# A change to a kernel

A Trainium2 kernel in raw Bass. Each change is traced through the code before it is run; then its result is given, and at the end why.

## The inputs

From the reference program:

~~~python
D_MODEL = 1024
BATCH = 1
SEQ = 512
DEPTH = 1
N_BRANCH = 4
MIX_WIDTH = D_MODEL // N_BRANCH
EPS = 1e-6
Q_BLOCK = 128
A_HEAD_DIM = 64
A_HEADS = MIX_WIDTH // A_HEAD_DIM
IDX_HEADS = 8
IDX_DIM = 32
TOPK_MAX = 256
POOL_WINDOWS = (2, 4, 8, 16)
POOL_GROUPS = len(POOL_WINDOWS)
POOL_GROUP_DIM = MIX_WIDTH // POOL_GROUPS
GMLP_CHUNK = 128
GMLP_GROUPS = 4
GMLP_GROUP_DIM = MIX_WIDTH // GMLP_GROUPS
SB_HEAD_DIM = 64
SB_HEADS = MIX_WIDTH // SB_HEAD_DIM
D_FF = ((8 * D_MODEL + 3 * 256 - 1) // (3 * 256)) * 256
SPLIT_SIZES = (
    MIX_WIDTH, MIX_WIDTH, MIX_WIDTH,
    IDX_HEADS * IDX_DIM,
    IDX_DIM,
    IDX_HEADS,
    MIX_WIDTH,
    MIX_WIDTH, MIX_WIDTH,
    MIX_WIDTH, MIX_WIDTH, MIX_WIDTH,
    N_BRANCH * D_MODEL,
)
D_IN = sum(SPLIT_SIZES)
kernel_name = "hybrid_gated_dsa_pool_gmlp_stickbreak"
_drawn_inputs = setup_inputs
def setup_inputs(seed: int = 0) -> dict:
    key = jax.random.key(seed)
    ks = jax.random.split(key, 17)
    f32 = jnp.float32
    def nrm(k, shape, s):
        return jax.random.normal(k, shape, f32) * s
    return {
        "x": nrm(ks[0], (BATCH, SEQ, D_MODEL), 1.0),
        "mix_norm": 1.0 + nrm(ks[1], (DEPTH, D_MODEL), 0.05),
        "w_in": nrm(ks[2], (DEPTH, D_MODEL, D_IN), D_MODEL ** -0.5),
        "attn_q_norm": 1.0 + nrm(ks[3], (DEPTH, A_HEAD_DIM), 0.05),
        "attn_k_norm": 1.0 + nrm(ks[4], (DEPTH, A_HEAD_DIM), 0.05),
        "pool_w": nrm(ks[5], (DEPTH, POOL_GROUPS, POOL_GROUP_DIM, POOL_GROUP_DIM), POOL_GROUP_DIM ** -0.5),
        "pool_scale": 1.0 + nrm(ks[6], (DEPTH, MIX_WIDTH), 0.05),
        "gmlp_norm": 1.0 + nrm(ks[7], (DEPTH, MIX_WIDTH), 0.05),
        "gmlp_w_s": nrm(ks[8], (DEPTH, GMLP_GROUPS, GMLP_CHUNK, GMLP_CHUNK), GMLP_CHUNK ** -0.5),
        "gmlp_b": 1.0 + nrm(ks[9], (DEPTH, GMLP_GROUPS, GMLP_CHUNK), 0.1),
        "w_branch": nrm(ks[10], (DEPTH, N_BRANCH, MIX_WIDTH, D_MODEL), MIX_WIDTH ** -0.5),
        "w_out": nrm(ks[11], (DEPTH, D_MODEL, D_MODEL), D_MODEL ** -0.5),
        "ffn_norm": 1.0 + nrm(ks[12], (DEPTH, D_MODEL), 0.05),
        "w_ffn_gate": nrm(ks[13], (DEPTH, D_MODEL, D_FF), D_MODEL ** -0.5),
        "w_ffn_up": nrm(ks[14], (DEPTH, D_MODEL, D_FF), D_MODEL ** -0.5),
        "w_ffn_down": nrm(ks[15], (DEPTH, D_FF, D_MODEL), D_FF ** -0.5),
    }
def setup_inputs(seed=0):
    import zlib
    import numpy as np
    out = dict(_drawn_inputs(seed))
    spreads = {}
    factors = {'attn_q_norm': 8.0,
     'attn_k_norm': 8.0,
     'gmlp_norm': 5.109,
     'pool_scale': 3.996,
     'gmlp_b': 2.821,
     'ffn_norm': 3.755}
    for name, (base, spread) in spreads.items():
        noise = np.random.default_rng([zlib.crc32(name.encode()), seed]).standard_normal(out[name].shape)
        drawn = base * np.exp(spread * noise) if base else spread * noise
        out[name] = __import__('jax').numpy.asarray(drawn.astype(out[name].dtype))
    for name, factor in factors.items():
        out[name] = (out[name] * factor).astype(out[name].dtype)
    return out
~~~

## The kernel

This version passes the check below. Parts that the changes do not touch are left out, as marked.

~~~python
from contextlib import ExitStack
import concourse.bass as bass
from concourse import mybir
ALU = mybir.AluOpType
ACT = mybir.ActivationFunctionType
AX = mybir.AxisListType
F32 = mybir.dt.float32
F32R = mybir.dt.float32r
BF16 = mybir.dt.bfloat16
P = 128
EPS = 1e-6
TOPK = 128
# ... lines 13 to 15 left out
HEAD_DIM = 64
# ... lines 17 to 22 left out
def hybrid_layer(nc, x, mix_norm, w_in, attn_q_norm, attn_k_norm, pool_w, pool_scale, gmlp_norm,
                 gmlp_w_s, gmlp_b, w_branch, w_out, ffn_norm, w_ffn_gate, w_ffn_up, w_ffn_down, out):
    _, SEQ, D = x.shape
    N_BRANCH, MIX = w_branch.shape[1:3]
    D_FF = w_ffn_gate.shape[2]
    TT = SEQ // P
    KT = D // P
    MT = MIX // P
    CW = 256
    CT = CW // P
    CHUNK = KT * CW
# ... lines 34 to 58 left out
        for half in range(2):
# ... lines 60 to 65 left out
    MIXER_CHUNKS = len(chunks)
# ... lines 67 to 85 left out
    for kind, _, _, cols, _ in chunks:
# ... lines 87 to 90 left out
    W_COLS = 14 * QUAD
    A11, A12, A22, S3, S2, S1, S4 = range(7)
    def w_at(c):
        if c < MIXER_CHUNKS:
            return c % 2 * CHUNK
        if chunks[c][0] == "ffn":
            return (7 * QUAD, 0)[(c - MIXER_CHUNKS) % 2]
        at = PLAIN[0] if c in PLAIN else max(d for d in down_at if d <= c)
        return (8 * QUAD, 0)[(c - at) % 2]
# ... lines 100 to 104 left out
    with ExitStack() as ctx:
        top = [(nc.sbuf_base + 63) // 64 * 64]
        def place(name, shape, dt=F32, at=None):
            size = 4
            for n in shape[1:]:
                size *= n
            if at is None:
                at = top[0]
                top[0] += (size + 63) // 64 * 64
            return nc.alloc_sbuf_tensor_at(name, shape, dt, offset=at)
        def sem(name):
            return ctx.enter_context(nc.semaphore(name))
        KB = 1024
        VECS = KT + 2 * MT + 2
        NORMS = 2 * TT * HEADS + TT
        X0 = top[0]
        x_sb = place("x_sb", [P, TT, D])
# ... lines 122 to 125 left out
        h_hi = place("h_hi", [P, KT, SEQ], F32R)
        h_lo = place("h_lo", [P, KT, SEQ], F32R)
        raw = place("raw", [P, 2, CHUNK])
        w_lo = place("w_lo", [P, W_COLS], F32R)
# ... lines 130 to 139 left out
        iq_hi = place("iq_hi", [P, 2, SEQ], F32R, at=L0 + 32 * KB)
        iq_lo = place("iq_lo", [P, 2, SEQ], F32R, at=L0 + 36 * KB)
# ... lines 142 to 145 left out
        s4 = place("s4", [P, MT, PW], at=L0 + 12 * KB + 16 * PW)
        s8 = place("s8", [P, 1, PW], at=L0 + 12 * KB + 24 * PW)
        s16 = place("s16", [P, 1, PW], at=L0 + 12 * KB + 28 * PW)
        A0 = L0 + (W_COLS - 2 * CHUNK) * 4
        h2 = place("h2", [P, TT, D], at=A0)
        ffn_gain = place("ffn_gain", [P, D], at=A0 + 16 * KB)
# ... lines 152 to 154 left out
        TWO = top[0]
        two = place("two", [P, 2, SEQ])
        assert A0 + 2 * FF_PART * SEQ * 4 <= top[0]
        w_hi = place("w_hi", [P, W_COLS], F32R)
# ... lines 159 to 164 stand in the diff
        root = place("root", [P, NORMS])
        rstd = place("rstd", [P, NORMS])
        newton = place("newton", [P, NORMS])
        sums = place("sums", [P, 2 * TT])
# ... lines 169 to 171 left out
        T0 = top[0]
# ... lines 173 to 175 left out
        S0 = top[0]
# ... lines 177 to 179 left out
        top[0] = S0 + 8 * KB
# ... lines 181 to 187 left out
        identb = place("identb", [P, P], BF16)
        later = place("later", [P, P], BF16)
        neg_tri = place("neg_tri", [P, P])
        neg_one = place("neg_one", [P, P])
# ... lines 192 to 198 stand in the diff
        gb = place("gb", [P, MT, P])
        pw = place("pw", [P, MT, HEAD_DIM])
        iw = place("iw", [P, TT, IDX_HEADS])
        ramp = place("ramp", [P, MT, PAD])
        window = place("window", [P, MT])
        inv_window = place("inv_window", [P, MT])
# ... lines 205 to 218 left out
        MIXN, PSC, GMN, QN, KN = 0, KT, KT + MT, KT + 2 * MT, KT + 2 * MT + 1
        bank = [ctx.enter_context(nc.psum_tensor(f"bank{i}", [P, 512], F32)) for i in range(8)]
# ... lines 221 to 224 left out
        def raw_quad(c, j, kk):
            return raw[:, c % 2, :].rearrange("p (kk k j c) -> p kk k j c", kk=2, k=KT // 2, j=CT)[:, kk, :, j, :]
        def quad(w, c, s, n=1):
            at = w_at(c) + s * QUAD
# ... lines 229 to 231 left out
            i = c - part_at[part]
            return part * PAIRS[0] + i // 2, i % 2
        names = """raw0 raw1 hi_ready lo_ready acc_chunks filled taken0 taken1
# ... lines 235 to 241 stand in the diff
            o_hi_ready o_lo_ready sb_filled softplus_ready stick_ready stick_hi_ready stick_lo_ready
            tail_filled beta_ready sb_out
            bias_ready logits_filled biased_ready prob_summed prob_ready prob_turned
# ... lines 245 to 249 left out
        S = {n: sem(n) for n in names}
        taken = [S["taken0"], S["taken1"]]
        raw_ready = [S["raw0"], S["raw1"]]
        x_ready = [S["x0"], S["x1s"], S["x2"], S["x3"]]
        hi_ready, lo_ready, filled = S["hi_ready"], S["lo_ready"], S["filled"]
# ... lines 255 to 257 left out
        IDX_SLOT = 2
        def split_early(c):
            return IDX_SLOT <= c - 2 < IDX_SLOT + 4
# ... lines 261 to 265 left out
        def wait_used(eng, c):
            kind, _, _, _, what = chunks[c]
            if kind == "ffn":
                eng.wait_ge(S["product_done"], 7 * (wino_index[c] + 1))
            elif kind != "acc":
                eng.wait_ge(filled, fill_at[c + 1])
            elif what[3]:
                eng.wait_ge(S["acc_filled"], TT * (what[0] + 1))
            else:
# ... lines 275 to 281 stand in the diff
                if c >= 2:
# ... lines 283 to 296 stand in the diff
                    for block_, part in enumerate((iq_hi, iq_lo, iq_hi)):
                        for q in range(4):
                            sp.dma_start(iq_stack[32 * block_:32 * block_ + 32, q::4, :].bitcast(F32),
                                         part[32 * q:32 * q + 32, :, :].bitcast(F32))\
                                .then_inc(S["iq_stacked"], 16)
                if c == 26:
                    sp.wait_ge(S["o_lo_ready"], O_DONE[2])
                    sp.wait_ge(S["logits_filled"], HEADS * TT)
                    sp.dma_start(x_sb[:, :, :], x[0].rearrange("(t p) d -> p t d", p=P)).then_inc(S["x_back"], 16)
            sp.wait_ge(S["mg_lo_ready"], KT)
            sp.dma_start(ffn_gain[:, :], ffn_norm[0:1, :].broadcast_to([P, D])).then_inc(S["gain_in"], 16)
            for c in range(MIXER_CHUNKS, NC):
                load(c)
            for tile in range(2 * TT):
                half, t = tile // TT, tile % TT
                sp.wait_ge(S["x1_taken"], 4 * TT + tile + 1)
                sp.dma_start(out[0, t * P:(t + 1) * P, half * HALF:(half + 1) * HALF],
                             x_sb[:, t, half * HALF:(half + 1) * HALF]).then_inc(S["stored"], 16)
            sp.wait_ge(S["stored"], 16 * 2 * TT)
        @block.gpsimd
        def _(pool):
            steps = [0]
            def link(ins):
                steps[0] += 1
                ins.then_inc(S["pool_step"], 1)
                pool.wait_ge(S["pool_step"], steps[0])
            def zero_rows(done, rows_of):
                for x in range(2):
                    pool.memset(rows_of(slice(64 - 64 * x, 128 - 64 * x), x).bitcast(F32), 0.0)\
                        .then_inc(S["rows_zeroed"], 1)
                    pool.wait_ge(S["rows_zeroed"], done + x + 1)
# ... lines 328 to 333 stand in the diff
            link(pool.memset(later[:, :], 0.0))
            pool.affine_select(out=later[:, :], in_=later[:, :], compare_op=ALU.is_gt, fill=MASKED, base=0,
                               pattern=[[1, P]], channel_multiplier=-1).then_inc(S["const_made"], 1)
            pool.memset(neg_one[:, :], -1.0).then_inc(S["const_made"], 1)
            link(pool.memset(neg_tri[:, :], -1.0))
            pool.affine_select(out=neg_tri[:, :], in_=neg_tri[:, :], compare_op=ALU.is_ge, fill=0.0, base=0,
                               pattern=[[-1, P]], channel_multiplier=1).then_inc(S["const_made"], 1)
            link(pool.memset(causal[:, :], 0.0))
# ... lines 342 to 384 left out
        def _(act):
            nact = nc.scalar
            steps = [0]
            def link(ins):
                steps[0] += 1
                ins.then_inc(S["act_step"], 1)
                act.wait_ge(S["act_step"], steps[0])
            def split(c):
                n = chunks[c][2] * chunks[c][3]
                act.wait_ge(raw_ready[c % 2], 16 * (c // 2 + 1))
                if before_at(c) is not None:
                    wait_used(act, before_at(c))
                nact.activation(w_hi[:, w_at(c):w_at(c) + n], raw[:, c % 2, 0:n], ACT.Copy).then_inc(hi_ready, 1)
            roots = [0]
            def take_root(at):
                roots[0] += 1
# ... lines 401 to 421 stand in the diff
                    for rows in (slice(0, 64), slice(64, 128)) if queries else (own,):
                        ins = nact.activation((q_stack if queries else k_stack)[rows, heads(x), :], src[own], ACT.Copy,
                                              scale=scale)
                ins.then_inc(S["q_hi_ready" if queries else "k_hi_ready"], 1)
            def evac(c):
# ... lines 427 to 433 stand in the diff
                    if what == "ik":
                        for q in range(2):
                            nact.activation(ik_stack[32 * q:32 * q + 32, :], b[0:32, :], ACT.Copy)
                        nact.activation(ikw[32:64, :], b[32:64, :], ACT.Copy).then_inc(S["ik_hi_ready"], 1)
                        continue
                    wide = b[:, :]
                    toks = b[:, :].rearrange("p (t c) -> p t c", t=2)
                    if what == "iq":
                        nact.activation(iq_hi[:, j, :], wide, ACT.Copy).then_inc(S["iq_hi_ready"], 1)
                        continue
                    if what in ("aq", "ak"):
                        ins = nact.activation(qk[:, int(what == "ak"), 2 * j:2 * j + 2, :], toks, ACT.Copy)
# ... lines 446 to 458 left out
                    else:
                        _, m, q = what
# ... lines 461 to 466 left out
            def indexer(b):
                for h in range(IDX_HEADS):
                    n = IDX_HEADS * (b - 1) + h
                    act.wait_ge(S["idx_filled"], n + 1)
                    if n >= 4:
                        act.wait_ge(S["relu_used"], n - 3)
                    w = P * (b + 1)
                    nact.activation(relu[:, n % 4, 0:w], bank[2 + n % 4][:, 0:w], ACT.Relu).then_inc(S["relu_ready"], 1)
            def turned_qk(which):
                for pair in range(2):
# ... lines 477 to 479 left out
                    nact.activation((qT, kT)[which][:, pair, :], bank[2 + 2 * which + pair][:, :], ACT.Copy,
                                    scale=vcol[:, v:v + 1]).then_inc(S["qk_evac"], 1)
            def softplus(h):
                if h == 0:
                    act.wait_ge(S["relu_used"], 3 * IDX_HEADS)
# ... lines 485 to 492 left out
            def stick_high(h):
                for i, (a, z) in enumerate(((0, 512), (512, 1024), (1024, 1280))):
                    act.wait_ge(S["stick_ready"], 3 * h + i + 1)
                    nact.activation(stick_hi[:, a:z], stick_buf[:, a:z], ACT.Copy).then_inc(S["stick_hi_ready"], 1)
# ... lines 497 to 515 left out
            def turned_prob(b):
                w = P * (b + 1)
                for h in range(HEADS):
# ... lines 519 to 521 left out
                    nact.activation(probT[:, h, 0:w], bank[2 + h][:, 0:w], ACT.Copy).then_inc(S["probT_ready"], 1)
            def out_parts(filled_sem, count, branch, b0, scale):
                for i in range(MT):
                    act.wait_ge(filled_sem, count)
                    s = {} if scale is None else {"scale": vcol[:, scale + i:scale + i + 1]}
                    nact.activation(o_hi[:, O_SET[branch], i, :], bank[b0 + i][:, :], ACT.Copy, **s)\
                        .then_inc(S["o_hi_ready"], 1)
            def slot(c):
                if IDX_SLOT <= c < IDX_SLOT + 3:
                    indexer(c - IDX_SLOT + 1)
                if c == 1:
                    act.wait_ge(S["ws_turned"], 1)
# ... lines 534 to 539 stand in the diff
                    take_root(slice(0, NORMS))
                if c == 7:
                    turned_qk(0)
                    turned_qk(1)
                    act.wait_ge(S["mixed_ready"], 1)
                    for i in range(MT):
                        nact.activation(o_hi[:, O_SET[0], i, :], mixed[:, i, :], ACT.Copy).then_inc(S["o_hi_ready"], 1)
                if c == 9:
                    out_parts(S["pool_filled"], 1, 1, 6, PSC)
                if D_SLOT <= c < D_SLOT + HEADS + 2:
                    k = c - D_SLOT
                    if k == 0:
                        nact.preload_act_table_set("natural_log_exp_and_others")
                    if k >= 2 and chunks[c][0] == "proj":
                        stick_out(k - 2)
                    if 1 <= k <= HEADS:
                        breaking(k - 1)
                    if k < HEADS:
                        softplus(k)
                        stick_high(k)
                if A_SLOT <= c <= A_SLOT + 2 * TT:
                    b, odd = (c - A_SLOT) // 2, (c - A_SLOT) % 2
                    if odd:
                        turned_prob(b)
                    elif b < TT:
                        soft_max(b)
                    else:
# ... lines 567 to 573 stand in the diff
                if split_early(c + 2):
                    split(c + 2)
                if c == D_SLOT + HEADS + 1:
                    act.wait_ge(S["sb_filled"], HEADS)
                    for queries, src in ((True, qT), (False, kT)):
                        stack_high(queries, src, lambda x: slice(x, HEADS, 2), 1.0)
                if chunks[c][0] == "proj" and chunks[c][4] == N_BRANCH - 1:
                    for d in range(KT):
                        act.wait_ge(S["proj_added"], (N_BRANCH - 2) * KT + d + 1)
                        nact.activation(h_hi[:, d, :], merged[:, d, :], ACT.Copy).then_inc(S["mg_hi_ready"], 1)
                slot(c)
            def h2_high(t):
                for half in range(2):
                    act.wait_ge(S["h2_turned"], 2 * t + half + 1)
# ... lines 588 to 591 left out
            def h2_copy(t):
                for half in range(2):
                    act.wait_ge(S["h2_lo_ready"], 2 * t + half + 1)
# ... lines 595 to 598 left out
            def square(a):
                t, half = a % TT, a // TT
                act.wait_ge(S["x1_taken"], a + 1)
                if a >= 2:
                    act.wait_ge(S["squares_summed"], a + 1)
                nact.activation(two[:, a % 2, :], x_sb[:, t, half * HALF:(half + 1) * HALF], ACT.Square,
                                accum_out=sums[:, a:a + 1]).then_inc(S["squares_summed"], 1)
# ... lines 606 to 624 left out
            def wino_split(c, step):
                m = wino_index[c]
                if step == 0:
                    act.wait_ge(raw_ready[c % 2], 16 * (c // 2 + 1))
                    wait_used(act, before_at(c))
                    nact.activation(quad(w_hi, c, A11, 2), raw[:, c % 2, :].rearrange("p (k c) -> p k c", c=CW)[:, :, 0:P],
                                    ACT.Copy).then_inc(S["quad_hi_ready"], 1)
# ... lines 632 to 667 left out
            for c in range(WINO[0], NC):
# ... lines 669 to 678 left out
                nact.activation(f0[:, T1ST], first[:, T1ST], ACT.Copy).then_inc(S["c11_seeded"], 1)
# ... lines 680 to 683 left out
                nact.activation(seventh[:, up, :], last[:, T1ST], ACT.Copy).then_inc(S["seventh_copied"], 1)
# ... lines 685 to 689 left out
                nact.activation(f0[:, T2ND], first[:, T1ST], ACT.Copy).then_inc(S["c12_seeded"], 1)
# ... lines 691 to 700 left out
        def _(dve):
            vec = nc.vector
            steps = [0]
            def link(ins):
                steps[0] += 1
                ins.then_inc(S["dve_step"], 1)
                dve.wait_ge(S["dve_step"], steps[0])
            def split(c):
                n = chunks[c][2] * chunks[c][3]
                dve.wait_ge(hi_ready, c + 1)
                at = slice(w_at(c), w_at(c) + n)
                vec.tensor_tensor(w_lo[:, at], raw[:, c % 2, 0:n], w_hi[:, at].bitcast(F32), ALU.subtract)\
                    .then_inc(lo_ready, 1)
            def split_half(c, second):
# ... lines 715 to 717 left out
                dve.wait_ge(hi_ready, c + 1)
                ins = vec.tensor_tensor(w_lo[:, at], raw[:, c % 2, part], w_hi[:, at].bitcast(F32), ALU.subtract)
                ins.then_inc(lo_ready if second else S["dve_step"], 1)
                steps[0] += not second
            roots = [0]
            def inverse_root(at):
                roots[0] += 1
                dve.wait_ge(S["root_ready"], roots[0])
                a, v, r, w = newton[:, at], stat[:, at], rstd[:, at], root[:, at]
                link(vec.reciprocal(r, w))
                link(vec.tensor_tensor(a, r, r, ALU.mult))
                link(vec.tensor_tensor(a, a, v, ALU.mult))
# ... lines 730 to 752 stand in the diff
                vec.tensor_copy(tri_r[:, :], neg_tri[:, :]).then_inc(S["signs_ready"], 1)
                dve.wait_ge(S["corr_made"], 1)
                link(vec.reciprocal(ramp[:, :, :], ramp[:, :, :]))
                for i in range(MT):
                    link(vec.tensor_scalar(ramp[:, i, :], ramp[:, i, :], window[:, i:i + 1], None, ALU.mult))
            def stack_low(queries, src, heads, low, scale):
                for x in range(2):
                    own, other = slice(64 * x, 64 * x + 64), slice(64 - 64 * x, 128 - 64 * x)
                    if queries:
                        ins = vec.scalar_tensor_tensor(out=low(own, x), in0=src[own], scalar=scale,
                                                       in1=q_stack[own, heads(x), :].bitcast(F32),
                                                       op0=ALU.mult, op1=ALU.subtract)
                    else:
                        ins = vec.tensor_tensor(k_stack[other, heads(x), :], src[own],
                                                k_stack[own, heads(x), :].bitcast(F32), ALU.subtract)
                return ins
            def indexer(b):
                w = P * (b + 1)
                acc = score[:, score_at[b]:score_at[b] + w]
                for h in range(IDX_HEADS):
                    n = IDX_HEADS * (b - 1) + h
                    dve.wait_ge(S["relu_ready"], n + 1)
                    if h > 0:
                        dve.wait_ge(S["relu_used"], n)
                    vec.scalar_tensor_tensor(out=acc, in0=relu[:, n % 4, 0:w], scalar=iw[:, b, h:h + 1],
                                             in1=causal[:, SEQ - w:SEQ] if h == 0 else acc,
                                             op0=ALU.mult, op1=ALU.add).then_inc(S["relu_used"], 1)
                dve.wait_ge(S["relu_used"], IDX_HEADS * b)
            def take_top(b, rounds, last=False):
# ... lines 782 to 786 left out
                if last:
                    vec.tensor_scalar(acc, acc, BETWEEN, MASKED, ALU.is_gt, ALU.mult).then_inc(S["bias_ready"], 1)
            def norm_sums():
# ... lines 790 to 800 left out
                vec.tensor_scalar(stat[:, 32:NORMS], mv[:, :, 1], EPS, None, ALU.add).then_inc(S["var_ready"], 1)
            def norm_scale():
                inverse_root(slice(0, NORMS))
                link(vec.tensor_scalar(rstd[:, 0:16], rstd[:, 0:16], SCALE, None, ALU.mult))
                for which in range(2):
                    v = qk[:, which].rearrange("p t (h e) -> p (t h) e", h=HEADS)
                    r = rstd[:, 16 * which:16 * which + 16].unsqueeze(2).broadcast_to([P, 16, HEAD_DIM])
                    vec.tensor_tensor(v, v, r, ALU.mult).then_inc(S["qk_scaled"], 1)
# ... lines 809 to 826 left out
            def pool_means():
# ... lines 828 to 832 left out
                for g, (s, i, up) in enumerate(tiles):
                    r = slice(64 * up, 64 * up + 64)
                    last = vec.scalar_tensor_tensor(out=s[r, i, PAD:PW], in0=s[r, i, PAD:PW],
# ... lines 836 to 838 left out
            def out_parts(branch, b0, scale):
                for i in range(MT):
# ... lines 841 to 843 left out
                    if scale is None:
                        ins = vec.tensor_tensor(lo, bank[b0 + i][:, :], hi, ALU.subtract)
                    else:
                        ins = vec.scalar_tensor_tensor(out=lo, in0=bank[b0 + i][:, :],
# ... lines 848 to 892 left out
            def slot(c):
                if c == 0:
                    constants()
                if IDX_SLOT <= c < IDX_SLOT + 3:
                    if c == IDX_SLOT:
                        dve.wait_ge(S["iw_ready"], 1)
                        dve.wait_ge(S["const_made"], 6)
                    indexer(c - IDX_SLOT + 1)
                if c == 4:
                    wait_chunk_taken(dve, 3)
                    norm_sums()
                if c == 5:
                    norm_scale()
                if c == 7:
                    gate_mixed()
                if c == 8:
                    pool_means()
                if c == 9:
                    out_parts(1, 6, PSC)
                if D_SLOT <= c < D_SLOT + HEADS + 2:
                    k = c - D_SLOT
                    if k >= 2:
                        stick_out(k - 2)
                    if k <= HEADS:
                        top_rounds(c)
                    if k < HEADS:
                        stick(k)
                        stick_low(k)
                    if k == HEADS + 1:
                        dve.wait_ge(S["q_hi_ready"], MT + 1)
                        stack_low(True, qT, lambda x: slice(x, HEADS, 2), lambda own, x: q_lo[own, x:HEADS:2, :], 1.0)
                        dve.wait_ge(S["k_hi_ready"], MT + 1)
                        stack_low(False, kT, lambda x: slice(x, HEADS, 2), None, 1.0).then_inc(S["stacks_ready"], 1)
                if A_SLOT <= c <= A_SLOT + 2 * TT:
                    b, odd = (c - A_SLOT) // 2, (c - A_SLOT) % 2
                    if not odd and b < TT:
                        biased(b)
                        normalised(b)
                    elif not odd:
                        out_parts(3, 6, None)
            def merged_low(d):
                dve.wait_ge(S["mg_hi_ready"], d + 1)
                vec.tensor_tensor(h_lo[:, d, :], merged[:, d, :], h_hi[:, d, :].bitcast(F32), ALU.subtract)\
# ... lines 936 to 942 stand in the diff
                    vec.tensor_tensor(ik_stack[64:96, :], bank[0][0:32, :], ik_stack[0:32, :].bitcast(F32),
                                      ALU.subtract).then_inc(taken[0], 1)
                if what == "iq":
# ... lines 946 to 952 stand in the diff
                if what in ("sq", "sk"):
                    for j in range(MT):
                        dve.wait_ge(S["q_hi_ready" if what == "sq" else "k_hi_ready"], j + 1)
                        b = (fill_at[c] + j) % 2
                        stack_low(what == "sq", bank[b], lambda x: 2 * j + x,
# ... lines 958 to 960 left out
                if split_early(c + 2):
                    split(c + 2)
                if kind == "proj":
                    for d in range(KT):
# ... lines 965 to 967 left out
                        dve.wait_ge(filled, f + 1)
# ... lines 969 to 981 left out
                if kind == "acc" and what[0] == 0 and what[3]:
                    for t in range(TT):
# ... lines 984 to 988 left out
                        vec.tensor_tensor(v, v, acc_bank(a)[:, :], ALU.add).then_inc(S["x1_taken"], 1)
                slot(c)
            def h2_low(t):
                for half in range(2):
                    dve.wait_ge(S["h2_hi_ready"], 2 * t + half + 1)
# ... lines 994 to 999 left out
            dve.wait_ge(S["squares_summed"], 2 + TT)
            link(vec.tensor_scalar(stat[:, 0:TT], sums[:, 0:TT], 1.0 / D, EPS, ALU.mult, ALU.add))
            dve.wait_ge(S["gain_in"], 16)
            def add_half(t):
                dve.wait_ge(S["acc_filled"], TT + t + 1)
                v = x_sb[:, t, HALF:D]
                vec.tensor_tensor(v, v, acc_bank(TT + t)[:, :], ALU.add).then_inc(S["x1_taken"], 1)
            def variance(t):
                dve.wait_ge(S["squares_summed"], 2 + TT + t + 1)
                vec.scalar_tensor_tensor(out=stat[:, t:t + 1], in0=sums[:, TT + t:TT + t + 1], scalar=1.0 / D,
                                         in1=stat[:, t:t + 1], op0=ALU.mult, op1=ALU.add).then_inc(S["var_ready"], 1)
            def scaled(t):
                vec.scalar_tensor_tensor(out=h2[:, t, :], in0=x_sb[:, t, :], scalar=rstd[:, t:t + 1],
                                         in1=ffn_gain[:, :], op0=ALU.mult, op1=ALU.mult)\
                    .then_inc(S["h2_scaled"], 1)
# ... lines 1015 to 1034 left out
            def block_sums():
# ... lines 1036 to 1038 left out
                for t in (0, 1):
                    last = vec.tensor_tensor(t_sum[:, T1, :, t * P:(t + 1) * P], turned(t, 0), b11[:, :, t * P:(t + 1) * P],
# ... lines 1041 to 1043 left out
                for t in (0, 1):
                    last = vec.tensor_tensor(t_sum[:, T2, :, t * P:(t + 1) * P], turned(t, 1),
# ... lines 1046 to 1111 left out
            for c in range(WINO[0], NC):
                if chunks[c][0] == "acc":
                    sums_ahead(c + 1)
                    split_ahead(c + 1, 0, 1, 2, 3)
                    group, _, _, last = chunks[c][4]
# ... lines 1117 to 1126 left out
                f0, f1, first, _ = wino_bank[up]
# ... lines 1128 to 1156 left out
        def _(pe):
            mm = nc.tensor.matmul
            def three(dst, l_hi, l_lo, r_hi, r_lo, start, stop):
                mm(dst, l_hi, r_hi, start=start, stop=False)
                mm(dst, l_hi, r_lo, start=False, stop=False)
                return mm(dst, l_lo, r_hi, start=False, stop=stop)
# ... lines 1163 to 1166 left out
            def rows_chunk(c, cols, bank_of):
                for j in range(cols // P):
# ... lines 1169 to 1173 left out
                    last.then_inc(filled, 1)
            def toks_chunk(c, f0, wait_bank, between):
                for j in range(2):
# ... lines 1177 to 1185 left out
                    last.then_inc(filled, 1)
            def proj_chunk(c, m):
                pe.wait_ge(S["o_lo_ready"], O_DONE[m])
                for d in range(KT):
# ... lines 1190 to 1194 left out
                    last.then_inc(filled, 1)
            def acc_chunk(c, l_hi, l_lo):
                _, _, nk, _, (group, k0, first, last_) = chunks[c]
                for k in range(nk):
# ... lines 1199 to 1207 left out
                    for t in range(TT):
# ... lines 1209 to 1212 left out
                        w = slice(w_at(c) + k * HALF, w_at(c) + (k + 1) * HALF)
                        end = last_ and k == nk - 1
                        ins = three(acc_bank(a)[:, :], l_hi[:, k0 + k, rows], l_lo[:, k0 + k, rows],
                                    w_hi[:, w], w_lo[:, w], first and k == 0, end)
                        if end:
                            ins.then_inc(S["acc_filled"], 1)
# ... lines 1219 to 1249 stand in the diff
                w = P * (b + 1)
                for h in heads:
                    n = IDX_HEADS * (b - 1) + h
                    if n >= 4:
                        pe.wait_ge(S["relu_ready"], n - 3)
                    mm(bank[2 + n % 4][:, 0:w], iq_stack[0:96, h, b * P:(b + 1) * P], ik_stack[0:96, 0:w],
                       start=True, stop=True).then_inc(S["idx_filled"], 1)
            def turn_qk(which):
                pe.wait_ge(S["qk_scaled"], which + 1)
                pe.wait_ge(S["relu_ready"], 3 * IDX_HEADS)
# ... lines 1260 to 1339 left out
            def slot(c):
                if c == 1:
                    pe.wait_ge(S["tril_made"], 1)
# ... lines 1343 to 1349 stand in the diff
                                                   ikw[32:32 + IDX_HEADS, t * P:(t + 1) * P],
                                                   ident[32:32 + IDX_HEADS, 32:32 + IDX_HEADS])
                    last.then_inc(S["iw_turned"], 1)
                if IDX_SLOT <= c < IDX_SLOT + 3:
                    indexer(c - IDX_SLOT + 1, range(0, 4))
                if c == 5:
                    pe.wait_ge(S["iw_ready"], 1)
                    pe.wait_ge(S["ws_ready"], 1)
                if c == 7:
                    mix_chunks()
                    turn_qk(0)
                    turn_qk(1)
                if c == 9:
                    pool_map()
                if D_SLOT <= c < D_SLOT + HEADS + 2:
                    k = c - D_SLOT
                    if k == 0:
# ... lines 1367 to 1371 left out
                        pe.wait_ge(S["relu_ready"], 3 * IDX_HEADS)
# ... lines 1373 to 1393 left out
                            attn_logits(b)
            def between(c, step):
                if IDX_SLOT <= c - 1 < IDX_SLOT + 3 and step <= 2:
# ... lines 1397 to 1402 stand in the diff
                    rows_chunk(c, cols, lambda j: take_bank(fill_at[c] + j))
                elif kind == "toks":
                    toks_chunk(c, fill_at[c], lambda j: take_bank(fill_at[c] + j), lambda step: between(c, step))
                elif kind == "proj":
                    proj_chunk(c, what)
                else:
                    acc_chunk(c, h_hi, h_lo)
                slot(c)
# ... lines 1411 to 1421 left out
            for pair in range(0, TT, 2):
                for c in range(MIXER_CHUNKS - 2, MIXER_CHUNKS):
                    k0 = chunks[c][4][1]
                    pe.wait_ge(hi_ready, c + 1)
                    pe.wait_ge(lo_ready, c + 1)
# ... lines 1427 to 1443 left out
            pe.wait_ge(hi_ready, first + 1)
            pe.wait_ge(lo_ready, first + 1)
            for half in range(2):
                cols = slice(half * SEQ // 2, (half + 1) * SEQ // 2)
                pe.wait_ge(S["h2_lo_ready"], TT * (half + 1))
# ... lines 1449 to 1468 left out
            def wino_chunk(c):
                m = wino_index[c]
                _, up = pair_of(c)
# ... lines 1472 to 1538 left out
~~~

## The check

Each version is built for the chip and then run in the instruction-level simulator with its race detector on. The run must end, and the outputs must be finite and agree with the reference within bounds. A version can fail by a data race, a semaphore race, a deadlock, NaN or inf, wrong values, a read of memory that it has not written, or a refusal by the build. The simulator fills memory that was never written with NaN and refuses most reads of bytes that still belong to an earlier tile.

## Change 1, to the kernel above

~~~diff
--- before.py
+++ after.py
@@ -159,6 +159,7 @@
         top[0] -= (W_COLS - 2 * CHUNK) * 4
         qT = place("qT", [P, MT, SEQ])
         kT = place("kT", [P, MT, SEQ])
+        AV = top[0]
         av = place("av", [P, TT, MIX])
         ident = place("ident", [P, P])
         stat = place("stat", [P, NORMS])
@@ -192,7 +193,8 @@
         tri_r = place("tri_r", [P, P], F32R)
         one_r = place("one_r", [P, P], F32R)
         causal = place("causal", [P, SEQ])
-        vrow = place("vrow", [VECS, P])
+        vrow = place("vrow", [KT, P])
+        vrow2 = place("vrow2", [VECS - KT, P], at=AV)
         vcol = place("vcol", [P, VECS])
         ws = place("ws", [P, 4, P], at=S0 + 12 * KB)
         wsT = place("wsT", [P, 4, P])
@@ -235,7 +237,7 @@
             x0 x1s x2 x3 vec_in ws_in gb_in pw_in gain_in x_back const_made corr_made tril_made
             squares_summed var_ready root_ready dve_step pool_step act_step
             rstd_ready h_scaled h_last_scaled h_turned h_hi_ready h_lo_ready vec_turned ws_ready ws_turned
-            iw_turned iw_ready ik_hi_ready iq_hi_ready iq_stacked idx_filled relu_ready relu_used
+            iw_turned iw_ready mix_in second_hi second_lo ik_hi_ready iq_hi_ready iq_stacked idx_filled relu_ready relu_used
             signs_ready q_hi_ready k_hi_ready stacks_ready rows_zeroed
             qk_scaled qk_turned qk_evac
             v_normed mix_filled mixed_ready windows_summed pooled_ready pool_filled
@@ -275,7 +277,7 @@
                 eng.wait_ge(S["acc_chunks"], sum(k[0] == "acc" and not k[4][3] for k in chunks[:c + 1]))
         @block.sync
         def _(sp):
-            for t in range(TT):
+            def load_x(t):
                 sp.dma_start(x_sb[:, t, :], x[0, t * P:(t + 1) * P, :]).then_inc(x_ready[t], 16)
             def load(c):
                 _, src, nk, cols, _ = chunks[c]
@@ -283,14 +285,13 @@
                     sp.wait_ge(lo_ready, c - 1)
                 dst = raw[:, c % 2, 0:nk * cols].rearrange("p (k c) -> p k c", c=cols)
                 sp.dma_start(dst, src).then_inc(raw_ready[c % 2], 16)
+            load_x(0)
+            load_x(1)
             load(0)
-            sp.dma_start(vrow[0:KT, :], mix_norm[0].rearrange("(k p) -> k p", p=P)).then_inc(S["vec_in"], 16)
-            sp.dma_start(vrow[PSC:PSC + MT, :], pool_scale[0].rearrange("(k p) -> k p", p=P)).then_inc(S["vec_in"], 16)
-            sp.dma_start(vrow[GMN:GMN + MT, :], gmlp_norm[0].rearrange("(k p) -> k p", p=P)).then_inc(S["vec_in"], 16)
-            for r, g in ((QN, attn_q_norm), (KN, attn_k_norm)):
-                for j in range(2):
-                    sp.dma_start(vrow[r:r + 1, j * HEAD_DIM:(j + 1) * HEAD_DIM], g).then_inc(S["vec_in"], 16)
-            for c in range(1, MIXER_CHUNKS):
+            load(1)
+            load_x(2)
+            load_x(3)
+            for c in range(2, MIXER_CHUNKS):
                 load(c)
                 if c == 4:
                     wait_chunk_taken(sp, 1)
@@ -328,6 +329,14 @@
             link(pool.memset(ident[:, :], 0.0))
             pool.affine_select(out=ident[:, :], in_=ident[:, :], compare_op=ALU.not_equal, fill=1.0, base=0,
                                pattern=[[-1, P]], channel_multiplier=1).then_inc(S["const_made"], 1)
+            pool.dma_start(vrow[0:KT, :], mix_norm[0].rearrange("(k p) -> k p", p=P)).then_inc(S["mix_in"], 16)
+            pool.dma_start(vrow2[PSC - KT:PSC - KT + MT, :], pool_scale[0].rearrange("(k p) -> k p", p=P))\
+                .then_inc(S["vec_in"], 16)
+            pool.dma_start(vrow2[GMN - KT:GMN - KT + MT, :], gmlp_norm[0].rearrange("(k p) -> k p", p=P))\
+                .then_inc(S["vec_in"], 16)
+            for r, g in ((QN, attn_q_norm), (KN, attn_k_norm)):
+                for j in range(2):
+                    pool.dma_start(vrow2[r - KT:r - KT + 1, j * HEAD_DIM:(j + 1) * HEAD_DIM], g).then_inc(S["vec_in"], 16)
             link(pool.memset(identb[:, :], 0.0))
             pool.affine_select(out=identb[:, :], in_=identb[:, :], compare_op=ALU.not_equal, fill=1.0, base=0,
                                pattern=[[-1, P]], channel_multiplier=1).then_inc(S["const_made"], 1)
@@ -401,21 +410,36 @@
                 act.wait_ge(S["var_ready"], roots[0])
                 nact.activation(root[:, at], stat[:, at], ACT.Sqrt).then_inc(S["root_ready"], 1)
             nact.preload_act_table_set("sqrt_and_others")
-            for t in (0, 2):
+            def squares_of(t):
                 act.wait_ge(x_ready[t], 16)
                 nact.activation(act_junk[:, t // 2, :], x_sb[:, t, :], ACT.Square, accum_out=stat[:, t:t + 1])\
                     .then_inc(S["squares_summed"], 1)
-            take_root(slice(0, TT))
+            def scaled(t):
+                act.wait_ge(S["rstd_ready"], t // 2 + 1)
+                nact.activation(x_sb[:, t, :], x_sb[:, t, :], ACT.Copy, scale=rstd[:, t:t + 1])\
+                    .then_inc(S["h_last_scaled"], 1)
+            def h_high(half):
+                cols = slice(half * SEQ // 2, (half + 1) * SEQ // 2)
+                for k in range(KT):
+                    n = half * KT + k
+                    act.wait_ge(S["h_turned"], n + 1)
+                    nact.activation(h_hi[:, k, cols], bank[3 + n % 5][:, 0:SEQ // 2], ACT.Copy,
+                                    scale=vcol[:, MIXN + k:MIXN + k + 1]).then_inc(S["h_hi_ready"], 1)
+            squares_of(0)
+            take_root(slice(0, 2))
             split(0)
-            act.wait_ge(S["rstd_ready"], 1)
-            nact.activation(x_sb[:, TT - 1, :], x_sb[:, TT - 1, :], ACT.Copy, scale=rstd[:, TT - 1:TT])\
-                .then_inc(S["h_last_scaled"], 1)
+            scaled(1)
             act.wait_ge(S["vec_turned"], 1)
-            link(nact.activation(vcol[:, :], bank[1][:, 0:VECS], ACT.Copy))
-            for k in range(KT):
-                act.wait_ge(S["h_turned"], k + 1)
-                nact.activation(h_hi[:, k, :], bank[2 + k % 6][:, :], ACT.Copy, scale=vcol[:, MIXN + k:MIXN + k + 1])\
-                    .then_inc(S["h_hi_ready"], 1)
+            link(nact.activation(vcol[:, 0:KT], bank[2][:, 0:KT], ACT.Copy))
+            h_high(0)
+            act.wait_ge(raw_ready[1], 16)
+            for half, ready in ((0, S["second_hi"]), (1, hi_ready)):
+                at = slice(half * CHUNK // 2, (half + 1) * CHUNK // 2)
+                nact.activation(w_hi[:, w_at(1) + at.start:w_at(1) + at.stop], raw[:, 1, at], ACT.Copy).then_inc(ready, 1)
+            squares_of(2)
+            take_root(slice(2, 4))
+            scaled(3)
+            h_high(1)
             def stack_high(queries, src, heads, scale):
                 for x in range(2):
                     own = slice(64 * x, 64 * x + 64)
@@ -427,7 +451,7 @@
                 kind, _, _, _, what = chunks[c]
                 for f in range(fill_at[c], fill_at[c + 1]):
                     j = f - fill_at[c]
-                    b = bank[f % 2]
+                    b = bank[2] if (what, j) == ("iq", 1) else bank[f % 2]
                     if f == fill_at[c + 1] - 1 and D_SLOT + 2 <= c < D_SLOT + HEADS + 2:
                         stick_out(c - D_SLOT - 2)
                     act.wait_ge(filled, f + 1)
@@ -534,6 +558,7 @@
                     nact.activation(wsT[:, :, :], bank[7][:, :].rearrange("p (g t) -> p g t", g=4), ACT.Copy)\
                         .then_inc(S["ws_ready"], 1)
                     act.wait_ge(S["iw_turned"], 1)
+                    link(nact.activation(vcol[:, KT:VECS], bank[6][:, 2 * P:2 * P + VECS - KT], ACT.Copy))
                     nact.activation(iw[:, :, :], bank[6][:, 0:TT * IDX_HEADS].rearrange("p (t h) -> p t h", t=TT),
                                     ACT.Copy).then_inc(S["iw_ready"], 1)
                 if c == 5:
@@ -567,7 +592,7 @@
                         wait_used(act, PROJ_AT[0])
                         out_parts(S["attn_out"], TT, 3, 6, None)
             for c in range(MIXER_CHUNKS):
-                if c + 1 < MIXER_CHUNKS and not split_early(c + 1):
+                if 1 < c + 1 < MIXER_CHUNKS and not split_early(c + 1):
                     split(c + 1)
                 if chunks[c][0] in ("rows", "toks"):
                     evac(c)
@@ -730,23 +755,38 @@
                 link(vec.tensor_scalar(a, a, -0.5, 1.5, ALU.mult, ALU.add))
                 vec.tensor_tensor(r, r, a, ALU.mult).then_inc(S["rstd_ready"], 1)
                 dve.wait_ge(S["rstd_ready"], roots[0])
-            for t in (1, 3):
+            def squares_of(t):
                 dve.wait_ge(x_ready[t], 16)
                 link(vec.tensor_tensor_reduce(out=dve_junk[:, t // 2, :], in0=x_sb[:, t, :], in1=x_sb[:, t, :],
                                               scale=1.0, scalar=0.0, op0=ALU.mult, op1=ALU.add,
                                               accum_out=stat[:, t:t + 1]))
-            dve.wait_ge(S["squares_summed"], 2)
-            vec.tensor_scalar(stat[:, 0:TT], stat[:, 0:TT], 1.0 / D, EPS, ALU.mult, ALU.add).then_inc(S["var_ready"], 1)
-            inverse_root(slice(0, TT))
-            for t in range(TT - 1):
+            def normed(half):
+                ts, t = slice(2 * half, 2 * half + 2), 2 * half
+                dve.wait_ge(S["squares_summed"], half + 1)
+                vec.tensor_scalar(stat[:, ts], stat[:, ts], 1.0 / D, EPS, ALU.mult, ALU.add).then_inc(S["var_ready"], 1)
+                inverse_root(ts)
                 vec.tensor_scalar(x_sb[:, t, :], x_sb[:, t, :], rstd[:, t:t + 1], None, ALU.mult)\
                     .then_inc(S["h_scaled"], 1)
+            def h_low(half):
+                cols = slice(half * SEQ // 2, (half + 1) * SEQ // 2)
+                for k in range(KT):
+                    n = half * KT + k
+                    dve.wait_ge(S["h_hi_ready"], n + 1)
+                    vec.scalar_tensor_tensor(out=h_lo[:, k, cols], in0=bank[3 + n % 5][:, 0:SEQ // 2],
+                                             scalar=vcol[:, MIXN + k:MIXN + k + 1], in1=h_hi[:, k, cols].bitcast(F32),
+                                             op0=ALU.mult, op1=ALU.subtract).then_inc(S["h_lo_ready"], 1)
+            squares_of(1)
+            normed(0)
             split(0)
-            for k in range(KT):
-                dve.wait_ge(S["h_hi_ready"], k + 1)
-                vec.scalar_tensor_tensor(out=h_lo[:, k, :], in0=bank[2 + k % 6][:, :],
-                                         scalar=vcol[:, MIXN + k:MIXN + k + 1], in1=h_hi[:, k, :].bitcast(F32),
-                                         op0=ALU.mult, op1=ALU.subtract).then_inc(S["h_lo_ready"], 1)
+            h_low(0)
+            for half, high, low in ((0, S["second_hi"], S["second_lo"]), (1, hi_ready, lo_ready)):
+                at = slice(half * CHUNK // 2, (half + 1) * CHUNK // 2)
+                to = slice(w_at(1) + at.start, w_at(1) + at.stop)
+                dve.wait_ge(high, 1 + half)
+                vec.tensor_tensor(w_lo[:, to], raw[:, 1, at], w_hi[:, to].bitcast(F32), ALU.subtract).then_inc(low, 1)
+            squares_of(3)
+            normed(1)
+            h_low(1)
             def constants():
                 dve.wait_ge(S["const_made"], 5)
                 vec.tensor_copy(one_r[:, :], neg_one[:, :])
@@ -936,7 +976,7 @@
                     .then_inc(S["mg_lo_ready"], 1)
             for c in range(MIXER_CHUNKS):
                 kind, _, _, _, what = chunks[c]
-                if c + 1 < MIXER_CHUNKS and kind != "proj" and not split_early(c + 1):
+                if 1 < c + 1 < MIXER_CHUNKS and kind != "proj" and not split_early(c + 1):
                     split(c + 1)
                 if what == "ik":
                     dve.wait_ge(S["ik_hi_ready"], 1)
@@ -946,7 +986,7 @@
                     for j in range(MT):
                         dve.wait_ge(S["iq_hi_ready"], j + 1)
                         b = (fill_at[c] + j) % 2
-                        vec.tensor_tensor(iq_lo[:, j, :], bank[b][:, :], iq_hi[:, j, :].bitcast(F32),
+                        vec.tensor_tensor(iq_lo[:, j, :], bank[2 if j else b][:, :], iq_hi[:, j, :].bitcast(F32),
                                           ALU.subtract).then_inc(taken[b], 1)
                 if what == "sq":
                     dve.wait_ge(S["o_lo_ready"], O_DONE[0])
@@ -1219,31 +1259,53 @@
                 if not last_:
                     ins.then_inc(S["acc_chunks"], 1)
             pe.wait_ge(S["const_made"], 1)
-            pe.wait_ge(S["vec_in"], 16 * 7)
-            nc.tensor.transpose(bank[1][:, 0:VECS], vrow[:, :], ident[0:VECS, 0:VECS]).then_inc(S["vec_turned"], 1)
-            def turn_h(k):
-                if k >= 6:
-                    pe.wait_ge(S["h_lo_ready"], k - 5)
-                for t in range(TT):
-                    if k == 0 and t < TT - 1:
-                        pe.wait_ge(S["h_scaled"], t + 1)
-                    elif k == 0:
-                        pe.wait_ge(S["h_last_scaled"], 1)
-                    last = nc.tensor.transpose(bank[2 + k % 6][:, t * P:(t + 1) * P], x_sb[:, t, k * P:(k + 1) * P],
-                                               ident[:, :])
+            for _ in range(58):
+                nc.tensor.transpose(bank[0][:, 0:P], ident[:, :], ident[:, :])
+            pe.wait_ge(S["mix_in"], 16)
+            nc.tensor.transpose(bank[2][:, 0:KT], vrow[:, :], ident[0:KT, 0:KT]).then_inc(S["vec_turned"], 1)
+            def turn_h(half, k):
+                n = half * KT + k
+                if n >= 5:
+                    pe.wait_ge(S["h_lo_ready"], n - 4)
+                for i, scaled in ((0, S["h_scaled"]), (1, S["h_last_scaled"])):
+                    if k == 0:
+                        pe.wait_ge(scaled, half + 1)
+                    last = nc.tensor.transpose(bank[3 + n % 5][:, i * P:(i + 1) * P],
+                                               x_sb[:, 2 * half + i, k * P:(k + 1) * P], ident[:, :])
                 last.then_inc(S["h_turned"], 1)
-            for k in range(6):
-                turn_h(k)
-            pe.wait_ge(hi_ready, 1)
-            pe.wait_ge(lo_ready, 1)
-            for k in range(KT):
-                if k + 6 < KT:
-                    turn_h(k + 6)
-                pe.wait_ge(S["h_lo_ready"], k + 1)
-                w = slice(k * P, (k + 1) * P)
-                last = three(bank[0][:, :], w_hi[:, w], w_lo[:, w], h_hi[:, k, :], h_lo[:, k, :],
-                             k == 0, k == KT - 1)
-            last.then_inc(filled, 1)
+            def first_chunks():
+                for k in range(5):
+                    turn_h(0, k)
+                pe.wait_ge(hi_ready, 1)
+                pe.wait_ge(lo_ready, 1)
+                for half in range(2):
+                    cols = slice(half * SEQ // 2, (half + 1) * SEQ // 2)
+                    for k in range(KT):
+                        pe.wait_ge(S["h_lo_ready"], half * KT + k + 1)
+                        if k + 5 < KT:
+                            turn_h(half, k + 5)
+                        w = slice(w_at(0) + k * P, w_at(0) + (k + 1) * P)
+                        last = three(bank[0][:, cols], w_hi[:, w], w_lo[:, w], h_hi[:, k, cols], h_lo[:, k, cols],
+                                     k == 0, k == KT - 1)
+                    if half:
+                        last.then_inc(filled, 1)
+                    for j in range(MT):
+                        for k in range(KT):
+                            if half == 0 and j == 0 and k == 0:
+                                pe.wait_ge(S["second_hi"], 1)
+                                pe.wait_ge(S["second_lo"], 1)
+                            elif half == 0 and j == 0 and k == KT // 2:
+                                pe.wait_ge(hi_ready, 2)
+                                pe.wait_ge(lo_ready, 2)
+                            w = slice(w_at(1) + k * CW + j * P, w_at(1) + k * CW + (j + 1) * P)
+                            last = three(bank[1 + j][:, cols], w_hi[:, w], w_lo[:, w], h_hi[:, k, cols], h_lo[:, k, cols],
+                                         k == 0, k == KT - 1)
+                            if (half, j, k) == (0, 1, 4):
+                                for d in range(5):
+                                    turn_h(1, d)
+                        if half:
+                            last.then_inc(filled, 1)
+            first_chunks()
             def indexer(b, heads):
                 if b == 1 and heads[0] == 0:
                     pe.wait_ge(S["iq_stacked"], 16 * 12)
@@ -1343,7 +1405,9 @@
                     for g in range(4):
                         last = nc.tensor.transpose(bank[7][:, g * P:(g + 1) * P], ws[:, g, :], ident[:, :])
                     last.then_inc(S["ws_turned"], 1)
-                    pe.wait_ge(S["h_lo_ready"], KT)
+                    pe.wait_ge(S["h_lo_ready"], 2 * KT)
+                    pe.wait_ge(S["vec_in"], 16 * 6)
+                    nc.tensor.transpose(bank[6][:, 2 * P:2 * P + VECS - KT], vrow2[:, :], ident[0:VECS - KT, 0:VECS - KT])
                     wait_chunk_taken(pe, 0)
                     for t in range(TT):
                         last = nc.tensor.transpose(bank[6][:, t * IDX_HEADS:(t + 1) * IDX_HEADS],
@@ -1397,6 +1461,9 @@
                     indexer(c - IDX_SLOT, range(2 + 2 * step, 4 + 2 * step))
             for c in range(1, MIXER_CHUNKS - 2):
                 kind, _, _, cols, what = chunks[c]
+                if c == 1:
+                    slot(c)
+                    continue
                 pe.wait_ge(hi_ready, c + 1)
                 pe.wait_ge(lo_ready, c + 1)
                 if kind == "rows":
~~~

### Trace

1. Hunks in order.
   - Placement: `AV` names the offset of `av`. `vrow` shrinks to `[KT, P]`, and `vrow2` `[VECS - KT, P]` is laid over `av`.
   - Semaphores: `mix_in`, `second_hi`, `second_lo` are added.
   - SP: the order becomes x0, x1, chunk 0, chunk 1, x2, x3. The loop starts at 2.
   - Pool: seven small DMAs, one on `mix_in` and six on `vec_in`.
   - ACT: squares, roots, scaling and `h_hi` in two halves; chunk 1 split in two halves; iq j=1 read from bank 2; the rest of `vcol` read from bank 6; no `split(1)` in the loop.
   - DVE: the mirror of ACT.
   - PE: 58 transposes into bank 0, `vrow` into bank 2, h tiles in banks 3 to 7, chunks 0 and 1 computed together in banks 0, 1, 2. Slot 1 transposes `vrow2` into bank 6, and c == 1 skips its matmuls.

2. Constants: KT=8, MT=2, TT=4, SEQ=512, VECS=8+4+2=14. So `vrow` is [8,128] and `vrow2` is [6,128]. PSC=8, GMN=10, QN=12, KN=13 give `vrow2` rows 0-1, 2-3, 4 and 5, and both 64-column halves of rows 4 and 5 are written. The DMA count is 2+4=6, which matches `pe.wait_ge(S["vec_in"], 16 * 6)`. `mix_in` reaches 16 from one DMA. Every read row is written.

3. Can `vrow2` meet `av` data? It needs 512 bytes of the 4096 per partition. Its reader is the slot 1 transpose. The `av` evacuation waits on a `filled` value from a later matmul on the same engine, and the Trainium skill's TensorE page says that matmuls start and complete in program order. The DMAs landed before the transpose. No earlier printed write touches `av`.

4. Root counters. ACT `squares_of(0)` gives `squares_summed` 1. DVE squares x1 under `link`, waits for 1, raises `var_ready` to 1, and `take_root(slice(0, 2))` raises `root_ready` to 1. `rstd_ready` 1 releases `scaled(1)` since 1//2+1=1. The second round uses 2 throughout, with 3//2+1=2. The later NORMS root takes index 3 on both engines, and `var_ready` is then 3. The FFN wait `2 + TT` still holds, because ACT still gives two early increments.
   In-place scaling: DVE overwrites x0 after ACT's square (`squares_summed`), and ACT overwrites x1 after DVE's linked reduce. Tiles 2 and 3 follow the same pattern. The `stat` and `rstd` columns are disjoint between halves.

5. PSUM rotation of h tiles, n = 8*half + k, bank 3 + n%5.
   - n=0..4 use banks 3..7 with no wait.
   - n=5 waits `h_lo_ready` 1, which frees tile 0 in bank 3.
   - n=8 waits 4 and takes bank 6, last used by n=3.
   - n=12 waits 8 and takes bank 5; n=15 waits 11 and takes bank 3, last used by n=10.
   DVE reads each bank only after `h_hi_ready` n+1, so ACT and DVE never read one bank together, and DVE's increment covers both readers. Writes cover columns 0:256, exactly what is read.

6. Is there a cycle? PE at half 0, k=0 waits `h_lo_ready` 1, then turns n=5, and so on to n=7. ACT thus finishes `h_high(0)` and reaches chunk 1, which needs only `raw_ready[1]` 16. DVE finishes `h_low(0)`, then takes `second_hi` 1 and `hi_ready` 2. Neither needs PE beyond n=7. At (0,1,4) PE waits `h_scaled` 2 and `h_last_scaled` 2. DVE reaches `normed(1)` after its chunk 1 halves, and ACT reaches `squares_of(2)` after its own, so both arrive. In half 1, k=0 waits 9, produced from tile n=8 already turned; n=13 needs 9. The last trip waits 16. No cycle.

7. Chunk 1 weights: CHUNK=2048, halves of 1024, k*256 for k=0..3 in the first. PE waits `second_hi`/`second_lo` at j=0,k=0 and `hi_ready`/`lo_ready` 2 at k=4. `w_at(1)`=2048 is clear of chunk 0's 1024 columns. The `1 < c + 1` guard removes only `split(1)`, so `hi_ready` and `lo_ready` still count chunks. SP `load(3)` waits `lo_ready` 2, which DVE's second subtract raises; VectorE is strict FIFO, and that subtract itself waited for ACT's reads.

8. Accumulation flags. In bank 0, half 0 opens at k=0 and closes at k=7 on columns 0:256; half 1 reopens for 256:512. The skill's PSUM page says that a starting matmul clears bits of the whole bank but not data. Group one is already complete, so it keeps its sums. Banks 1 and 2 behave alike, and interleaved turns go to banks 3 to 7. The 58 transposes leave bits in bank 0 that the k=0 start clears.

9. Bank 2. The `vrow` result is read by ACT under `link` before `h_hi_ready` 1; PE writes bank 2 again only after `h_lo_ready` 8, so it is ordered. iq fills are f=1 (bank 1) and f=2 (bank 2, `taken[0]`). ACT's `("iq", 1)` and DVE's `bank[2 if j else b]` agree. Is bank 2 safe from the indexer's n=0? `iq_stacked` 192 is waited first, and those DMAs follow `wait_chunk_taken(sp, 1)`. The body of `wait_chunk_taken` is left out, but DVE's iq_lo subtract, which makes that read, raises `taken[b]`, so the wait likely covers it. Later fill f=4 enters bank 0 after two `taken[0]` increments, a valid order.

10. Slot 1. The bank 7 transposes of `ws` come before the `h_lo_ready` 16 wait, yet `first_chunks` already waited for 16 at half 1, k=7. Bank 6 holds iw in 0:32 and vectors in 256:262, disjoint. ACT copies after `iw_turned`, an increment on a later transpose. The vector transpose reads partitions 0-5 and the iw ones 32-39, different row tiles into one bank. The skill warns that such writes must not coincide. Between them stands `wait_chunk_taken(pe, 0)`, which need not order the two. Overlap is conceivable on silicon; it remains a residual risk.

11. `vcol` 8:14 readers: ACT's are later and linked, and DVE passes `iw_ready` 1 in slot 2, after the copy. Slot 9's DVE scale comes later still.

12. Left out: the places of `act_junk` and `dve_junk`, whose second halves are now written after `h_hi` has begun, and Pool's waits before overwriting storage over `x_sb`. A literal `h_turned` or `h_lo_ready` KT there would be too early now, and an `h_scaled` of 3 would never come. The printed lines do not show one.

13. Weighing: every printed count closes. The riskiest new access is iq j=1 in bank 2, closed by the matching ACT/DVE selection and the `iq_stacked` wait. The leftover risks are the row-tile neighbours in bank 6 and the unseen waits. The forecast is that it passes.

Verdict before the run: it passes the check (chance of passing: 75 in 100).

### Result

The version failed with a data race.

~~~text
PsumBankConflict: PSUM bank conflict (core 0): PE WRITE(bank6) and the earlier PE WRITE(bank6) both use PSUM bank 6, partitions 0-31, and nothing orders them: the earlier instruction is PE instruction #240 and engine PE is only synchronized with PE instructions through #187. PSUM collision: two Tensor Engine matmuls from different row tiles (stationary operands at SBUF partitions 0 and 32, tiling mode 32x128) write the same PSUM bank quadrant (partitions 0-127 and 0-127) without ordering. The PE array runs different row tiles of one tiling mode concurrently; on trn2 this is NRT error 1004 (PSUM_COLLISION) at 4 or more fp32 columns per matmul and silently wrong sums at 1-2 columns.
Prior Instruction I-3388 :  PE Matmult wait:S[vec_in]>=96 out=[dt.float32@bank6_set+256:[[512, 128], [1, 6]]] in=[dt.float32@ident_84_set:[[128, 6], [1, 6]], dt.float32@vrow2_113_set:[[128, 6], [1, 128]]] start_tensor_calc=True stop_tensor_calc=True is_transpose=True tile_size=(32, 128) tile_position=(0, 0) 
Current Instruction I-3390 :  PE Matmult wait:S[taken0]>=1 out=[dt.float32@bank6_set:[[512, 128], [1, 8]]] in=[dt.float32@ident_84_set+4128:[[128, 8], [1, 8]], dt.float32@ikw_97_set+16384:[[512, 8], [1, 128]]] start_tensor_calc=True stop_tensor_calc=True is_transpose=True tile_size=(32, 128) tile_position=(32, 0) 
~~~

## Trying a fix

Step 10 found it: the earlier write, I-3388, is the `vrow2` transpose at row tile 0; the current one, I-3390, is an `ikw` transpose at row tile 32. The wait `taken0>=1` leaves PE synchronized only through #187, so #240 is uncovered. PE needs its completion before the loop.

~~~diff
--- before.py
+++ after.py
@@ -1408,5 +1408,7 @@
                     pe.wait_ge(S["h_lo_ready"], 2 * KT)
                     pe.wait_ge(S["vec_in"], 16 * 6)
-                    nc.tensor.transpose(bank[6][:, 2 * P:2 * P + VECS - KT], vrow2[:, :], ident[0:VECS - KT, 0:VECS - KT])
+                    nc.tensor.transpose(bank[6][:, 2 * P:2 * P + VECS - KT], vrow2[:, :], ident[0:VECS - KT, 0:VECS - KT])\
+                        .then_inc(S["vec_turned"], 1)
+                    pe.wait_ge(S["vec_turned"], 2)
                     wait_chunk_taken(pe, 0)
                     for t in range(TT):
~~~

The `vrow2` transpose raises `vec_turned` to 2 on completion, and PE waits for it before the row tile 32 transposes. The ACT wait for 1 stays safe: the second increment follows `h_lo_ready` 16, which depends on that wait. No cycle arises, since PE waits on its own earlier instruction. The other risk is a second fault hidden behind this one, likely in left-out waits over `x_sb` or the junk tiles. Chance of passing: 80 in 100.

The patched version passed the check.

The run confirms that waiting for `vec_turned` 2 orders the two bank 6 writes and that the second increment does not race with ACT's wait for 1; the patched version was not run on a chip. The patch cures the fault: PE waits for the vector transpose itself. It gives up only the overlap of that transpose with the iw transposes, and keeps the rest of the change.

## Why change 1 failed

The rule comes from the message and the Trainium skill's PSUM page: TensorE writes from different row tiles of one tiling mode into one PSUM bank and quadrant must be ordered. Disjoint columns do not help.

Before the change the vector transpose wrote bank 1, and before the iw transposes bank 6 took only full-height h transposes, separated from the iw ones by `pe.wait_ge(S["h_lo_ready"], KT)`.

A chip could be harmed, since both writes are wide enough for the error that the page gives. Whether they overlap in time there was not run.

The trace in hindsight. Step 10 reached the very pair: "partitions 0-5 and the iw ones 32-39, different row tiles into one bank". It also saw that `wait_chunk_taken(pe, 0)` "need not order the two". It then filed this under "conceivable on silicon; it remains a residual risk", as if such a pair would not fail a run with the race detector on. Step 13 carried it as a leftover and forecast a pass. Its claim that iq j=1 in bank 2 was the riskiest new access was wrong: the failing access was the one in bank 6.

The printed code was enough to raise the alarm. The `vec_in` and `h_lo_ready` waits stand before the vector transpose, and `filled` for chunk 0 was raised in `first_chunks()`, before slot 1. A wait for that chunk to be taken can therefore be met while the vector transpose is in flight. The body of `wait_chunk_taken` is left out, but the message shows its wait as `taken0>=1`. In-order completion, used in step 3, does not stop row tiles from running concurrently.

The patched version puts a wait on the vector transpose's own completion at that place.

To carry over. When a change lets two TensorE matmuls or transposes write one bank, compare the row tiles that their operands occupy; if these are different row tiles of one tiling mode and the outputs share a quadrant, require a wait that depends on the first one's completion or an explicit drain between them, and treat the absence of both as a failure.
